# A change to a kernel

A Trainium2 kernel in raw Bass. Each change is traced through the code before it is run; then its result is given, and at the end why.

## The inputs

From the reference program:

~~~python
D_MODEL = 1024
BATCH = 1
SEQ = 512
DEPTH = 2
GRID_W = 64
CTX_LEN = 256
BRANCH = 256
MIX_WIDTH = 4 * BRANCH
CONV_K = 3
ATT_HEADS = 4
ATT_KV_HEADS = 2
HEAD_DIM = 64
ROPE_THETA = 10000.0
Q_BLOCK = 128
HG_HEADS = 4
HG_DK = BRANCH // HG_HEADS
HG_DV = BRANCH // HG_HEADS
HG_CHUNK = 64
FN_GROUPS = 4
FN_DIM = BRANCH // FN_GROUPS
EPS = 1e-6
IN_SPLITS = (256, 256, 256, 256,
             256, 128, 128, 256,
             256, 256, 256, 256, 256,
             256, 256)
IN_COLS = 3584
DEPTH_2 = 1
MEM_LEN = 256
ATTN_HEADS = 8
ATTN_KV_HEADS = 2
ATTN_HEAD_DIM = 64
ATTN_GROUP = ATTN_HEADS // ATTN_KV_HEADS
WINDOW = 128
ATTN_BLOCK = 128
DN_HEADS = 4
DN_HEAD_K = 128
DN_HEAD_V = 128
DN_CONV = 5
DN_CHUNK = 64
N_DIRS = 2
CROSS_HEADS = 4
CROSS_HEAD_DIM = D_MODEL // CROSS_HEADS
D_FF = -(-8 * D_MODEL // (3 * 256)) * 256
ATTN_WIDTH = ATTN_HEADS * ATTN_HEAD_DIM
DN_WIDTH = DN_HEADS * DN_HEAD_V
MIX_WIDTH_2 = ATTN_WIDTH + DN_WIDTH
_drawn_inputs = setup_inputs
def setup_inputs(seed=0):
    out = dict(first_inputs(seed))
    for name, value in second_inputs(seed + 1).items():
        if name != "x":
            out[name + "_2"] = value
    return out
def setup_inputs(seed=0):
    import zlib
    import numpy as np
    out = dict(_drawn_inputs(seed))
    spreads = {}
    factors = {'ctx': 6.41,
     'q_norm_g': 8.0,
     'k_norm_g': 8.0,
     'hgrn_lb': 4.22,
     'hgrn_norm_g': 2.711,
     'g_dn_out_2': 4.08,
     'attn_sink_2': 41.129,
     'g_mix_post_2': 3.407,
     'g_cross_pre_2': 4.478,
     'g_mem_2': 2.889,
     'g_cross_post_2': 12.92,
     'g_ffn_pre_2': 10.842,
     'g_ffn_post_2': 22.671}
    for name, (base, spread) in spreads.items():
        noise = np.random.default_rng([zlib.crc32(name.encode()), seed]).standard_normal(out[name].shape)
        drawn = base * np.exp(spread * noise) if base else spread * noise
        out[name] = __import__('jax').numpy.asarray(drawn.astype(out[name].dtype))
    for name, factor in factors.items():
        out[name] = (out[name] * factor).astype(out[name].dtype)
    return out
~~~

## The kernel

This version passes the check below. Parts that the changes do not touch are left out, as marked.

~~~python
from contextlib import ExitStack
import numpy as np
import concourse.bass as bass
from concourse import mybir
F32 = mybir.dt.float32
F32R = mybir.dt.float32r
I32 = mybir.dt.int32
ALU = mybir.AluOpType
ACT = mybir.ActivationFunctionType
AX = mybir.AxisListType
P = 128
D = 1024
# ... lines 13 to 15 left out
CH = 128
NCH, NLAT = TOK // CH, LAT // CH
EPS = 1e-6
DEPTH = 2
HD = 64
RING = 5
CHUNK = KT * P
HG_LEVELS = 6
# ... lines 24 to 31 left out
N_MOD = 3 * KT
MOD_FIRST = 2 * KT
N_GATE = N_MOD - MOD_FIRST
FOURIER_CHUNKS = {0: NLAT // 2 + 1, 1: NLAT // 2}
def chunk_plan():
    at, plan = 0, {}
# ... lines 38 to 63 left out
    at, out = 0, {}
# ... lines 65 to 68 left out
CONST_COLS, N_CONST = table([("ident", P), ("ones", P), ("pick", 2), ("pad", 62), ("ones_head", P), ("rot_pair", P), ("cos", LAT), ("sin", LAT),
# ... lines 70 to 80 left out
    at, plan = 0, {}
# ... lines 82 to 92 left out
def build(nc, tokens, mem, positions, weights, const_d, const2_d, par_d, out):
    with ExitStack() as ctx:
        def sb(name, shape, dt=F32):
            return ctx.enter_context(nc.sbuf_tensor(name, shape, dt))
        def sem(name):
            return ctx.enter_context(nc.semaphore(name))
# ... lines 99 to 118 left out
        wide_ps = ctx.enter_context(nc.psum_tensor("wide_ps", [P, 2, 1024], F32))
        pair_ps = ctx.enter_context(nc.psum_tensor("pair_ps", [P, 1024], F32))
        duo_ps = ctx.enter_context(nc.psum_tensor("duo_ps", [P, 1024], F32))
        xn_t = xn[:, :].rearrange("p (k t) -> p k t", k=KT)
        cst = {n: const[:, a:b] for n, (a, b) in CONST_COLS.items()}
# ... lines 124 to 127 left out
        row_max, neg_max, row_sum, row_inv = (small[:, 168 + 8 * n:176 + 8 * n] for n in range(4))
# ... lines 129 to 151 left out
        dve_chain, act_chain, pool_chain = sem("dve_chain"), sem("act_chain"), sem("pool_chain")
# ... lines 153 to 171 left out
        at_s, at_max, at_exp, at_p, at_pt_ps, at_pt, at_o_ps, at_out = (
            sem(n) for n in ("at_s", "at_max", "at_exp", "at_p", "at_pt_ps", "at_pt", "at_o_ps", "at_out"))
# ... lines 174 to 197 left out
        def keys_of(c):
            return (0, TOK) if c < NLAT else (LAT, TOK)
        ATT0 = {0: 0, 1: len(att_pairs(0))}
        ATT_TURNS = [3 if c < NLAT else 1 for ly in range(DEPTH) for _, c in att_pairs(ly)]
        TURN0 = [sum(ATT_TURNS[0:p]) for p in range(len(ATT_TURNS) + 1)]
        level_count = lambda ly, j, l, d: ((2 * ly + j) * HG_LEVELS + l) * 2 + d + 1
        qk_square, qk_root, qk_turned = root, qe_2[:, :], state_flat
        SILU_TILES = list(HQ) + [t + j for t in (HZ, AZ, FZ, CZ) for j in range(2)]
        def qk_tiles(ly):
            return [(AQ, width(ly, AQ)), (AQ + 1, width(ly, AQ)), (AK, TOK)]
        def hg_order(d):
# ... lines 209 to 214 stand in the diff
        ft_buf = xn[:, 2 * TOK:2 * TOK + 12 * 2 * P].rearrange("p (t f) -> p t f", f=2 * P)
        def ft_groups(ly):
            return [(s, j, 2 * g) for s in (0, 1)[:2 - ly] for j in range(2) for g in range((NLAT, 2)[s] // 2)]
        ft_units = lambda ly: [(s, j) for s in (0, 1)[:2 - ly] for j in range(2)]
        FT_GROUP0 = {0: 0, 1: len(ft_groups(0))}
        ft_group_count = lambda s, j: (2, 4, 5, 6)[2 * s + j]
        ft_bank = lambda s, j: (duo_ps, pair_ps)[s][:, 512 * j:512 * j + 512]
        ft_group_bank = lambda g: (pair_ps[:, :], wide_ps[:, 1, :])[g % 4 // 2][:, 512 * (g % 2):512 * (g % 2) + 512]
# ... lines 223 to 226 left out
        mod_ps = [duo_ps[:, 512 + 2 * N_MOD * ly:512 + 2 * N_MOD * (ly + 1)] for ly in range(DEPTH)]
        def mod_row_ps(ly, b):
            if ly == 0 and b < 4:
                return wide_ps[:, b % 2, 0:2 * P]
            if ly == 0 and b < KT:
                return pair_ps[:, 512 * (b % 2):512 * (b % 2) + 2 * P]
            return duo_ps[:, 768:1024]
        first_mod_ps = lambda b: duo_ps[:, 512 * (1 - b % 2):512 * (1 - b % 2) + 2 * MOD_FIRST]
# ... lines 235 to 262 left out
        tile_2 = place(22 * LAT).rearrange("p (n t) -> p n t", t=LAT)
# ... lines 264 to 310 left out
        row_max2, neg_max2, row_sum2, row_inv2, sink_e = (small[:, 212 + 4 * n:216 + 4 * n] for n in range(5))
# ... lines 312 to 359 left out
        WIN = [(i, c) for i in range(4) for c in range(NLAT)]
        win_bank = lambda n, r: wide_ps[:, n % 2, 512 * r:512 * r + 512]
        win_turned = pair_ps[:, :].rearrange("p (r t) -> p r t", r=2)
        win_stat = lambda v, n: v[:, 2 * (n % 2):2 * (n % 2) + 2]
        CROSS = [(hd, c) for hd in range(4) for c in range(NLAT)]
        def window_keys(c):
            a, b = max(c - 1, 0), min(c + 2, NLAT)
            return a * P, b * P, (a - c + 1) * P, (b - c + 1) * P
# ... lines 368 to 374 left out
        w_s, w_max, w_exp, w_p, w_pt_ps, w_pt, w_o_ps, w_out_s = (
            sem(n) for n in ("w_s", "w_max", "w_exp", "w_p", "w_pt_ps", "w_pt", "w_o_ps", "w_out"))
# ... lines 377 to 395 left out
        def _(sp):
# ... lines 397 to 412 left out
            with sp.Fori(0, turns) as turn:
                for s in range(RING):
                    sp.wait_ge(chunk_used, turn * RING + (lead - RING + s + 1))
                    sp.dma_start(ring[:, s, :], weights[turn * RING + (lead + s)]).then_inc(landed[s], 16)
# ... lines 417 to 425 left out
        def _(pool):
            def link(ins):
                pool_count[0] += 1
                ins.then_inc(pool_chain, 1)
                pool.wait_ge(pool_chain, pool_count[0])
# ... lines 431 to 449 left out
            def split_mix(ly):
# ... lines 451 to 456 left out
                pool.wait_ge(at_out, ATT0[ly] + len(att_pairs(ly)) // 2)
# ... lines 458 to 506 left out
            for n, c in enumerate(DN_CHUNKS):
                for d in range(2):
                    qk = dn_qk(dn_unit(d, chunk_at(d, c)))
                    pool.tensor_tensor(qk, qk, cst2[f"tri{d}"].unsqueeze(1).broadcast_to([P, 4, CH]), ALU.mult).then_inc(dn_qk_ready, 1)
# ... lines 511 to 520 left out
            pool.wait_ge(w_out_s, len(WIN))
# ... lines 522 to 535 left out
        def _(act):
            act_count = [0]
            def link(ins):
                act_count[0] += 1
                ins.then_inc(act_chain, 1)
                act.wait_ge(act_chain, act_count[0])
# ... lines 542 to 549 left out
            def inverse_root(dst, src, scale, done):
                logs_and_exps()
                link(act.activation(dst, src, ACT.Ln, bias=eps[:, 0:1], scale=scale))
                act.activation(dst, dst, ACT.Exp, scale=-0.5).then_inc(done, 1)
# ... lines 554 to 577 left out
            def evacuate(stage, tile, chunks, w, dst, func=ACT.Copy, rows=P, bank=None, at=0):
# ... lines 579 to 583 left out
                act.activation(dst, wide_ps[0:rows, g % 2 if bank is None else bank, at:at + w], func).then_inc(evacuated, 1)
# ... lines 585 to 606 left out
            def modulate(ly):
                for k in range(KT):
                    act.wait_ge(mod_ready, (2 * (k + 1), 2 * KT + 2)[ly])
                    act.wait_ge(scaled, 8 * ly + k + 1)
                    for s, (a, b) in enumerate(pieces(TOK)):
                        act.activation(xn_t[:, k, a:b], xn_t[:, k, a:b], ACT.Identity, bias=mod[:, ly, k, s:s + 1],
                                       scale=mod_scale[:, ly, k, s:s + 1]).then_inc(xn_ready, 1)
# ... lines 614 to 618 left out
            def lower_bounds():
                act.wait_ge(lb_ready, 1)
                act.activation(lb, lb_e, other(ACT.Sigmoid)).then_inc(lb_ready, 1)
                act.activation(lb_rest, lb_e, other(ACT.Sigmoid), scale=-1.0).then_inc(lb_ready, 1)
            def gates(ly, j, d):
                f, k, one = hg_f(d), hg_k(j, d), slice(2 * d + j, 2 * d + j + 1)
                ins = act.activation(f, k, other(ACT.Sigmoid))
                if ly == 0:
                    act.activation(k, k, ACT.Sigmoid, scale=-1.0).then_inc(hg_gate, 1)
# ... lines 628 to 631 left out
                act.activation(k, k, ACT.Copy, scale=lb_rest[:, one]).then_inc(hg_gate, 1)
# ... lines 633 to 660 left out
            def values_by_token(ly, j):
# ... lines 662 to 664 left out
                act.activation(hg_v, duo_ps[:, 0:TOK].rearrange("p (c f) -> p c f", c=NCH), ACT.Copy).then_inc(vt_ready, 1)
# ... lines 666 to 695 left out
            def attention_exps(ly, n):
                p, (a, b) = ATT0[ly] + n, keys_of(att_pairs(ly)[n][1])
                for r in range(2):
                    m = 2 * p + r
                    act.wait_ge(at_max, m + 1)
                    act.activation(pair_probs(p)[:, r * (b - a):(r + 1) * (b - a)], wide_ps[:, r, a:b], ACT.Exp,
                                   bias=neg_max[:, m % 4:m % 4 + 1], scale=HD ** -0.5,
                                   accum_out=row_sum[:, m % 4:m % 4 + 1]).then_inc(at_exp, 1)
            def attention(ly):
                act.wait_ge(vt_ps, 3 * ly + 3)
                act.activation(v_tok, pair_ps[:, 0:TOK].rearrange("p (c f) -> p c f", c=NCH), ACT.Copy).then_inc(vt_ready, 1)
# ... lines 707 to 723 stand in the diff
                if p >= 2:
                    act.wait_ge(at_o_ps, p - 1)
                act.activation(pair_probs_t(p)[:, 512 * q:512 * q + 512], turn_bank(g), ACT.Copy).then_inc(at_pt, 1)
            def fourier_copy(ly, g):
                act.wait_ge(ft_a_ps, FT_GROUP0[ly] + g + 1)
# ... lines 729 to 733 left out
            def output(ly):
                act.wait_ge(mod_ready, 2 * KT + 3)
                for n in range(KT):
# ... lines 737 to 753 left out
                    for s, (a, b) in enumerate(pieces(w)):
                        ins = act.activation(resid[:, n % 2, a:b], wide_ps[:, g % 2, a:b], ACT.Copy,
                                             scale=mod[:, ly, 2 * KT + n, s:s + 1])
# ... lines 757 to 860 left out
            def first_gate_steps():
                act.wait_ge(gate_step, G_SUM)
                logs_and_exps()
                act.activation(beta, ab[:, :, 8:16], ACT.Exp, scale=-1.0).then_inc(gate_step, 1)
                link(act.activation(g_soft, g_tok, ACT.Abs))
                link(act.activation(g_soft, g_soft, ACT.Exp, scale=-1.0))
                act.activation(g_soft, g_soft, ACT.Ln, bias=1.0).then_inc(gate_step, 1)
                act.activation(a_exp, prm["a_log"], ACT.Exp).then_inc(gate_step, 1)
            weight_leads("proj_2", 1)
            evacuate("ab_2", 0, PLAN["ab_2"] + 1, LAT, ab_rows, rows=32)
            for t in range(22):
# ... lines 872 to 875 left out
                if t == CUM_TILE + 1:
                    act.wait_ge(gate_step, G_CUM)
                    logs_and_exps()
                    act.activation(g_exp, g_neg, ACT.Exp, scale=-1.0).then_inc(gate_step, 1)
# ... lines 880 to 882 left out
                if 0 <= q < 12:
                    act.wait_ge(cv_sum, q + 1)
                    act.activation(tile_2[:, DQ2 + q, :], conv_y[q % 2], other(ACT.Silu)).then_inc(cv_ready, 1)
                n = t - DQ2 - 3
                if 0 <= n < 8:
# ... lines 888 to 890 left out
                    act.activation(l2_square[:, n % 2, :], tile_2[:, DQ2 + n, :], ACT.Square).then_inc(l2_sq, 1)
# ... lines 892 to 898 left out
            act.activation(v_tok[:, 0:NLAT, :], duo_ps[:, 0:LAT].rearrange("p (c f) -> p c f", c=NLAT), ACT.Copy).then_inc(v2_ready, 1)
            def window_transposed(n):
                a, b, _, _ = window_keys(WIN[n][1])
                act.wait_ge(w_pt_ps, n + 1)
                if n >= 2:
                    act.wait_ge(w_o_ps, n - 1)
                act.activation(probs_t(n)[:, 0:2 * (b - a)].rearrange("p (r t) -> p r t", r=2), win_turned[:, :, 0:b - a],
                               ACT.Copy).then_inc(w_pt, 1)
            for n in range(len(WIN) + 2):
# ... lines 908 to 911 left out
                a, b, _, _ = window_keys(WIN[n][1])
                act.wait_ge(w_max, n + 1)
                for r in range(2):
                    p = probs(n)[:, r * (b - a):(r + 1) * (b - a)]
                    one = slice(2 * (n % 2) + r, 2 * (n % 2) + r + 1)
                    act.activation(p, p, ACT.Exp, bias=neg_max2[:, one], accum_out=row_sum2[:, one]).then_inc(w_exp, 1)
                act.activation(win_stat(sink_e, n), win_stat(sink_e, n), ACT.Exp).then_inc(w_exp, 1)
# ... lines 919 to 924 left out
            for n, c in enumerate(DN_CHUNKS):
                for d in range(2):
# ... lines 927 to 936 left out
                    if c != chunk_at(d, 0):
                        if d and n >= 2:
                            act.wait_ge(dn_qg, DN_GROWN[n - 2])
                        act.activation(q_grow(0, c) if d == 0 else dn_grow(n), ps, ACT.Exp).then_inc(dn_grown, 1)
                    act.activation(s_decay[:, c, 4 * d:4 * d + 4], ps[:, :, last], ACT.Exp).then_inc(dn_g_used, 1)
                    act.wait_ge(act_chain, done)
                    act.activation(e, e, ACT.Exp, scale=-1.0).then_inc(dn_e_ready, 1)
# ... lines 944 to 951 left out
            for v in (tri_across, tri_straight):
                act.activation(v, zero[:, 0:1].broadcast_to([P, 2048]), ACT.Copy).then_inc(tri_placed, 1)
            for n in range(2):
                act.wait_ge(dn_p_ps, n + 1)
                act.activation(dn_corner(n), dn_bank(6 + n), ACT.Copy, scale=-1.0).then_inc(dn_p, 1)
# ... lines 957 to 985 left out
            def gained_leads(n, gain, before, stage):
                weight_leads(stage, 2)
                for k in range(KT):
                    act.wait_ge(x_ready, before + k + 1)
                    act.activation(as_r(lead_tile(k)[:, 0:LAT]), x_2[:, k, :], ACT.Copy, scale=prm[gain][:, k:k + 1]).then_inc(norm_lead, 1)
# ... lines 991 to 996 left out
            for m in range(len(CROSS) + 2):
# ... lines 998 to 1002 left out
                if m < len(CROSS):
                    one = slice(m % 4, m % 4 + 1)
# ... lines 1005 to 1007 left out
                    act.activation(probs(m)[:, 0:CTX], quad(m)[:, 0:CTX], ACT.Exp, bias=neg_max2[:, one],
                                   scale=256 ** -0.5, accum_out=row_sum2[:, one]).then_inc(c_exp, 1)
            closed("co", N_CROSS_POST, 1, "gu")
            gained_leads(N_FFN_PRE, "g_ffn_pre", KT, "gu")
            for t in range(44):
                if t:
                    leads_after("gu", t, "down")
                if t % 2 == 0:
                    act.wait_ge(evacuated, EVAC["gu"] + t + 1)
                    act.activation(tile_2[:, t // 2, :], tile_2[:, t // 2, :], other(ACT.Silu)).then_inc(ffn_gate, 1)
# ... lines 1018 to 1025 left out
            for i, (a, b) in enumerate(TOKEN_HALVES):
                act.wait_ge(last_half, i + 1)
                act.activation(y_2[:, KT - 1, a:b], wide_ps[:, g % 2, 512 * i:512 * i + b - a], ACT.Copy).then_inc(evacuated, 1)
# ... lines 1029 to 1035 left out
        def _(dve):
            dve_count = [0]
            def link(ins):
                dve_count[0] += 1
                ins.then_inc(dve_chain, 1)
                dve.wait_ge(dve_chain, dve_count[0])
            def modulation(ly):
                dve.wait_ge(mod_turned, len(MOD_BLOCKS))
                bias = prm["b_mod"][:, ly * N_MOD:(ly + 1) * N_MOD].unsqueeze(2).broadcast_to([P, N_MOD, 2])
                dve.tensor_tensor(mod[:, ly], mod_ps[ly].rearrange("p (n s) -> p n s", s=2), bias, ALU.add).then_inc(mod_ready, 1)
# ... lines 1046 to 1049 left out
            def first_modulation(b):
                dve.wait_ge(mod_turned, b + 1)
                bias = prm["b_mod"][:, b:b + KT + 1:KT].unsqueeze(2).broadcast_to([P, 2, 2])
                dve.tensor_tensor(mod[:, 0, b:b + KT + 1:KT], first_mod_ps(b).rearrange("p (n s) -> p n s", s=2)[:, b:b + KT + 1:KT], bias, ALU.add).then_inc(mod_ready, 1)
                dve.wait_ge(mod_ready, 2 * b + 1)
                dve.scalar_tensor_tensor(out=mod_scale[:, 0, b], in0=mod[:, 0, KT + b], scalar=1.0,
                                         in1=prm["norm_g"][:, b:b + 1].broadcast_to([P, 2]), op0=ALU.add, op1=ALU.mult).then_inc(mod_ready, 1)
            def first_gates():
                dve.wait_ge(mod_turned, len(MOD_BLOCKS))
                bias = prm["b_mod"][:, MOD_FIRST:N_MOD].unsqueeze(2).broadcast_to([P, N_GATE, 2])
# ... lines 1060 to 1081 left out
            def level(ly, j, l):
                w, b = width(ly, HQ[0]), 1 << l
                cols = 32 * len(chunk_list(ly))
                for d in range(2):
# ... lines 1086 to 1107 left out
                    dve.tensor_tensor(k, k, first(f, mine).broadcast_to([P, TOK // (2 * b), b]), ALU.mult).then_inc(lev_ready, 1)
# ... lines 1109 to 1125 left out
            def diagonal(ly, j):
# ... lines 1127 to 1129 left out
                dve.tensor_tensor(v, duo_ps[:, 0:w], v, ALU.mult).then_inc(hg_t, 1)
            def hgrn_out(ly, j):
# ... lines 1132 to 1135 left out
                o = proj[:, HI[j], 0:w].rearrange("p (c a t) -> p c a t", a=2, t=HD)
                ps = pair_ps[:, :].rearrange("p (a x) -> p a x", a=2)[:, :, 0:w // 2].rearrange("p a (c t) -> p c a t", t=HD)
# ... lines 1138 to 1147 left out
            def queries_keys(ly):
                for n, (t, w) in enumerate(qk_tiles(ly)):
# ... lines 1150 to 1155 left out
                    link(dve.tensor_tensor(qk_turned[:, 0:LAT], duo_ps[:, 0:LAT], cst["sin"], ALU.mult))
                    link(dve.tensor_tensor(x[:, 0:LAT], x[:, 0:LAT], cst["cos"], ALU.mult))
                    dve.tensor_tensor(x[:, 0:LAT], x[:, 0:LAT], qk_turned[:, 0:LAT], ALU.add).then_inc(qk_ready, 1)
            def attention_max(ly, n):
                p, (a, b) = ATT0[ly] + n, keys_of(att_pairs(ly)[n][1])
                for r in range(2):
                    m = 2 * p + r
                    one = slice(m % 4, m % 4 + 1)
                    dve.wait_ge(at_s, p + 1)
                    link(dve.tensor_reduce(row_max[:, one], wide_ps[:, r, a:b], AX.X, ALU.max))
                    dve.tensor_scalar(neg_max[:, one], row_max[:, one], -HD ** -0.5, None, ALU.mult).then_inc(at_max, 1)
            def attention(ly):
                pairs = att_pairs(ly)
# ... lines 1169 to 1182 stand in the diff
                        fourier_gate(ly, *ft_units(ly)[n - 1])
                    if n >= 3:
# ... lines 1185 to 1191 stand in the diff
                dve.wait_ge(ft_free, 4 * ly + 2 * s + j + 1)
                dve.tensor_tensor(fz, ft_sums(s, j), fz, ALU.mult).then_inc(ft_out, 1)
            def fourier(ly):
                for s, j in ft_units(ly):
                    h, y, t = ft_half(s), ft_bank(s, j), ft_sums(s, j)
                    back = bass.AP(tensor=t.tensor, offset=t.offset + 2 * h - 1, ap=[t.ap[0], [-1, h - 1]])
# ... lines 1198 to 1249 left out
            for ly in range(DEPTH):
# ... lines 1251 to 1289 left out
                dve.wait_ge(at_out, ATT0[ly] + len(att_pairs(ly)))
# ... lines 1291 to 1308 left out
            def half_turn():
# ... lines 1310 to 1312 left out
                turn = 2 * np.pi
# ... lines 1314 to 1358 left out
            dve.tensor_tensor(g_tok, ab[:, :, 0:8], prm["dt_bias"].unsqueeze(1).broadcast_to([P, NLAT, 8]), ALU.add).then_inc(gate_step, 1)
            dve.wait_ge(rope_table, 1)
            for n in range(5):
# ... lines 1362 to 1369 left out
                if n == 2:
                    dve.wait_ge(gate_step, G_CUM_PS)
                    for d in range(2):
                        dve.tensor_scalar(g_neg[:, :, 4 * d:4 * d + 4], duo_ps[:, 16 * d:16 * d + 16].rearrange("p (c n) -> p c n", c=NLAT),
# ... lines 1374 to 1377 left out
            for q in range(12):
                x, y = tile_2[:, DQ2 + q, :], conv_y[q % 2]
# ... lines 1380 to 1396 left out
            for n in range(len(WIN) + 4):
                if n < len(WIN):
                    i, c = WIN[n]
                    a, b, ma, mb = window_keys(c)
# ... lines 1401 to 1403 left out
                    for r in range(2):
                        one = slice(2 * (n % 2) + r, 2 * (n % 2) + r + 1)
                        link(dve.tensor_tensor_reduce(probs(n)[:, r * (b - a):(r + 1) * (b - a)], win_bank(n, r)[:, 0:b - a],
                                                      cst2["window"][:, ma:mb], HD ** -0.5, sinks[:, i, r:r + 1], ALU.add, ALU.max,
                                                      row_max2[:, one]))
                    link(dve.tensor_scalar(win_stat(neg_max2, n), win_stat(row_max2, n), -1.0, None, ALU.mult))
# ... lines 1410 to 1428 stand in the diff
                for d in range(2):
                    u = dn_unit(d, chunk_at(d, c))
                    last = CH - 1 if d == 0 else 0
                    kk, kq, e = by_head(dn_bank(2 + n % 2)), by_head(dn_bank(4 + n % 2)), dn_e(n, d)
                    dve.wait_ge(dn_kq_ps, n + 1)
                    dve.wait_ge(dn_e_ready, 2 * n + d + 1)
# ... lines 1435 to 1444 left out
            def squares_solved():
                dve.wait_ge(tri_placed, TRI_COPIED)
                dve.wait_ge(tri_turned, TRI_TURNED)
                link(dve.tensor_tensor(tri_pack, tri_pack, cst2["strict"].unsqueeze(1).broadcast_to([P, SQ, SQ]), ALU.mult))
                link(dve.transpose(tri_solve, tri_pack.rearrange("p m c -> p c m")))
                link(dve.memset(o_flat[:, 1024:2048:SQ + 1], 1.0))
                for j in range(1, SQ - 1):
# ... lines 1452 to 1454 left out
                    link(dve.tensor_tensor(tmp, tri_solve[:, j, j + 1:SQ].unsqueeze(1).broadcast_to([P, j, left]),
                                           tri_solve[:, 0:j, j:j + 1].broadcast_to([P, j, left]), ALU.mult))
                    link(dve.tensor_tensor(rows, rows, tmp, ALU.add))
                for n, (to, frm) in enumerate(((tri_across, tri_solve.rearrange("p c r -> p r c")), (tri_straight, tri_solve))):
                    dve.wait_ge(tri_placed, TRI_COPIED + n + 1)
                    for g, run in enumerate(SQUARE):
                        at = SQ * (g % 2)
                        dve.transpose(to[run].rearrange("p (m t) -> p t m", t=HD)[:, at:at + SQ, :], frm[run]).then_inc(tri_turned, 1)
            def half_masked(p):
                d = p % 2
                mask = cst2[f"inv{d}"].unsqueeze(1).broadcast_to([P, 8, HD])
                to_8 = lambda v: v.rearrange("p (n t) -> p n t", t=HD)
# ... lines 1467 to 1587 left out
            for m in range(len(CROSS) + 4):
                if m < len(CROSS):
                    one = slice(m % 4, m % 4 + 1)
                    dve.wait_ge(c_s, m + 1)
                    link(dve.tensor_reduce(row_max2[:, one], quad(m)[:, 0:CTX], AX.X, ALU.max))
                    dve.tensor_scalar(neg_max2[:, one], row_max2[:, one], -256 ** -0.5, None, ALU.mult).then_inc(c_max, 1)
                if 1 <= m <= len(CROSS):
                    n = m - 1
                    one = slice(n % 4, n % 4 + 1)
                    dve.wait_ge(c_exp, n + 1)
                    link(dve.reciprocal(row_inv2[:, one], row_sum2[:, one]))
                    dve.tensor_scalar(probs(n)[:, 0:CTX], probs(n)[:, 0:CTX], row_inv2[:, one], None, ALU.mult).then_inc(c_p, 1)
                if m >= 4:
# ... lines 1601 to 1603 left out
                    dve.tensor_copy(o_c[:, 2 * hd:2 * hd + 2, c * CH:(c + 1) * CH],
                                    duo_ps[:, 512 * (n % 2):512 * (n % 2) + 256].rearrange("p (e t) -> p e t", e=2)).then_inc(c_out, 1)
# ... lines 1606 to 1608 left out
            for t in range(22):
# ... lines 1610 to 1615 left out
                dve.tensor_tensor(tile_2[:, t, :], tile_2[:, t, :], up_2[t % 2], ALU.mult).then_inc(ffn_ready, 1)
# ... lines 1617 to 1629 left out
        def _(pe):
# ... lines 1631 to 1699 left out
            def last_close(half):
# ... lines 1701 to 1705 left out
                pe.matmul(ps, cst["ones"], squares(N_FFN_POST)[:, 1, a:b], start=False, stop=True).then_inc(sq_used, 1)
# ... lines 1707 to 1810 left out
            def scores(ly, j, l, d):
# ... lines 1812 to 1821 left out
                for c in chunk_list(ly):
                    for a, tokens_half in enumerate(HALF):
                        for r, rows in enumerate(HALF):
                            last = pe.matmul(score_bank(d, r)[tokens_half, 32 * c:32 * c + 32], hg_k(j, d)[rows, chunk_cols(c, a)],
                                             halves(hg_q(d)[rows, chunk_cols(c, a)], 1 << l)[:, :, 1 - d, :], start=True, stop=True,
                                             skip_group_check=True)
# ... lines 1828 to 1837 left out
            def carried(ly, j):
# ... lines 1839 to 1847 left out
                for a in range(2):
                    last = pe.matmul(out_bank(a)[:, 0:64], zero[0:1, :], cst["cos"][0:1, 0:64], start=False, stop=True,
                                     skip_group_check=True)
# ... lines 1851 to 1903 left out
            def query_key_sums(ly, tile):
# ... lines 1905 to 1907 left out
                if 1 <= n <= 3:
# ... lines 1909 to 1911 left out
                        pe.wait_ge(qk_ready, m)
                    pe.matmul(duo_ps[:, 0:LAT], cst["rot_pair"], proj[:, qk_tiles(ly)[n - 1][0], 0:LAT], start=True, stop=True).then_inc(qk_rot, 1)
                if n <= 2:
                    t, w = qk_tiles(ly)[n]
                    m = 3 * ly + n
                    pe.wait_ge(qk_sq, m + 1)
# ... lines 1918 to 1923 stand in the diff
                    for r in range(2):
                        rows = slice(64 * r, 64 * r + 64)
                        last = pe.matmul(wide_ps[:, r, a:b], proj[rows, AQ + i, c * CH:(c + 1) * CH],
                                         proj[rows, AK, a:b], start=True, stop=True)
# ... lines 1928 to 1935 stand in the diff
                    if n == 1:
                        pe.wait_ge(ft_free, (4, 6)[ly])
# ... lines 1938 to 1952 stand in the diff
                        if n >= 4:
                            pe.wait_ge(at_out, p - 3)
                        for t in range((b - a) // P):
                            for r in range(2):
                                at = r * (b - a) + t * P
                                last = pe.matmul(duo_ps[64 * r:64 * r + 64, 512 * (p % 2):512 * (p % 2) + CH],
                                                 v_tok[:, a // P + t, 64 * r:64 * r + 64], pair_probs_t(p - 2)[:, at:at + P],
                                                 start=t == 0, stop=t == (b - a) // P - 1, skip_group_check=True)
                        last.then_inc(at_o_ps, 1)
            def fourier(ly):
                chunk = PLAN[f"dft{ly}"]
                first = FT_GROUP0[ly]
                for g, (s, j, t0) in enumerate(ft_groups(ly)):
# ... lines 1966 to 1968 left out
                    for e in range(2):
                        last = pe.matmul(ft_group_bank(g)[:, 2 * P * e:2 * P * e + 2 * P],
                                         proj[:, FU + j, lo + (t0 + e) * P:lo + (t0 + e + 1) * P], cst["dft_ch"], start=True, stop=True)
# ... lines 1972 to 1974 left out
                for s in (0, 1)[:2 - ly]:
                    n_t, h = (NLAT, 2)[s], ft_half(s)
                    for j in range(2):
                        pe.wait_ge(ft_a, first + ft_group_count(s, j))
                        for tt in range(n_t):
# ... lines 1980 to 1982 left out
                            pe.matmul(ft_bank(s, j)[:, 0:h + 1], a[:, 0:P], wt[:, base:base + h + 1], start=tt == 0, stop=False,
                                      skip_group_check=True)
                            last = pe.matmul(ft_bank(s, j)[:, h + 1:2 * h], a[:, P:2 * P], wt[:, base + h + 1:base + 2 * h], start=False,
                                             stop=tt == n_t - 1, skip_group_check=True)
# ... lines 1987 to 1994 left out
                        else:
                            pe.matmul(ft_bank(s, j)[:, 0:64], zero[0:1, :], cst["cos"][0:1, 0:64], start=False, stop=True,
                                      skip_group_check=True).then_inc(ft_y_ps, 1)
# ... lines 1998 to 2111 left out
            for t in range(22):
# ... lines 2113 to 2124 left out
                if 0 <= n < 5:
# ... lines 2126 to 2130 left out
                    pe.matmul(pair_ps[:, 512 * (n % 2):512 * (n % 2) + LAT], cst2["rot_half"], tile_2[:, n, :], start=True,
                              stop=True).then_inc(rp_rot, 1)
                n = t - 11
                if 0 <= n < 8:
# ... lines 2135 to 2139 left out
                    pe.matmul(pair_ps[:, 512 * (n % 2):512 * (n % 2) + LAT], cst["ones"], l2_square[:, n % 2, :], start=True,
# ... lines 2141 to 2146 left out
            for c in range(NLAT):
                last = pe.transpose(duo_ps[:, c * CH:(c + 1) * CH], tile_2[:, AV2, c * CH:(c + 1) * CH], cst["ident"])
# ... lines 2149 to 2151 left out
            for n in range(len(WIN) + 3):
                if n < len(WIN):
                    i, c = WIN[n]
                    a, b, _, _ = window_keys(c)
                    if n >= 2:
                        pe.wait_ge(w_max, n - 1)
                    for r in range(2):
                        rows = slice(64 * r, 64 * r + 64)
                        last = pe.matmul(win_bank(n, r)[:, 0:b - a], tile_2[rows, i, c * CH:(c + 1) * CH], tile_2[rows, AK2, a:b],
                                         start=True, stop=True)
                    last.then_inc(w_s, 1)
# ... lines 2163 to 2169 stand in the diff
                        for t in range((b - a) // P):
# ... lines 2171 to 2176 stand in the diff
                    a, b, _, _ = window_keys(c)
                    pe.wait_ge(w_pt, m + 1)
                    if m >= 2:
                        pe.wait_ge(w_out_s, m - 1)
                    for t in range((b - a) // P):
                        for r in range(2):
                            at = r * (b - a) + t * P
                            last = pe.matmul(duo_ps[64 * r:64 * r + 64, 512 * (m % 2):512 * (m % 2) + CH],
                                             v_tok[:, a // P + t, 64 * r:64 * r + 64], probs_t(m)[:, at:at + P],
                                             start=t == 0, stop=t == (b - a) // P - 1, skip_group_check=True)
                    last.then_inc(w_o_ps, 1)
            def four(out_ap, lhs, rhs, **flags):
# ... lines 2189 to 2191 left out
            pe.wait_ge(w_out_s, len(WIN))
            pe.wait_ge(l2_ready, 8)
            pe.wait_ge(gate_step, G_DONE)
            for n, c in enumerate(DN_CHUNKS):
                run = slice(c * CH, (c + 1) * CH)
                wide = lambda v: v.broadcast_to([P, P])
# ... lines 2198 to 2203 left out
                four(by_head(dn_bank(2 + n % 2)), lambda hd: tile_2[:, DK2 + hd, run], lambda hd: tile_2[:, DK2 + hd, run])
                four(by_head(dn_bank(4 + n % 2)), lambda hd: tile_2[:, DK2 + hd, run], lambda hd: tile_2[:, DQ2 + hd, run]).then_inc(dn_kq_ps, 1)
                if n:
                    pe.wait_ge(dn_tok, n)
                for hd in range(4):
                    pe.transpose(by_head(dn_bank(6))[:, hd, :], tile_2[:, DK2 + hd, run], cst["ident"])
                for hd in range(4):
                    last = pe.transpose(by_head(dn_bank(7))[:, hd, :], tile_2[:, DV2 + hd, run], cst["ident"])
                last.then_inc(dn_tok_ps, 1)
            def half_products(p):
# ... lines 2214 to 2218 left out
                for m in range(8):
                    for rows in HALF:
                        last = pe.matmul(dn_bank(p % 2)[rows, HD * m:HD * m + HD], dn_lower(2 * p + m // 4)[rows, m % 4, rows],
                                         dn_inv_t(p)[rows, HD * m:HD * m + HD], start=True, stop=True, skip_group_check=True)
                last.then_inc(dn_y_ps, 1)
            def inverse_products(p):
# ... lines 2225 to 2231 left out
                for m in range(8):
# ... lines 2233 to 2236 left out
                    for rows in HALF:
                        last = pe.matmul(halves(dn_bank(4 + p % 2)[rows, at], SQ)[:, :, 1 - side, :], dn_half(p)[rows, at],
                                         halves(dn_inv(p)[rows, at], SQ)[:, :, 1 - side, :], start=True, stop=True,
                                         skip_group_check=True)
# ... lines 2241 to 2262 left out
            for s in range(NLAT):
                at = [chunk_at(d, s) for d in range(2)]
                run = [slice(c * CH, (c + 1) * CH) for c in at]
                if s:
                    for d in range(2):
                        pe.wait_ge(dn_s, 2 * s + d - 1)
                        four(by_head(dn_bank(d)), lambda hd: tile_2[:, DK2 + hd, run[d]], lambda hd: s_dn[:, d, hd, :]).then_inc(dn_ks_ps, 1)
                    pe.wait_ge(dn_qg, DN_GROWN[NLAT - 1])
                    for d in range(2):
                        pe.wait_ge(dn_o, 2 * s + d - 1)
                        for hd in range(4):
                            pe.matmul(by_head(dn_bank(6 + d))[:, hd, :], s_dn[:, d, hd, :], q_grow(d, at[d])[:, hd, :], start=hd == 0, stop=False,
                                      skip_group_check=True)
# ... lines 2276 to 2289 left out
                for d in range(2):
                    u = dn_unit(d, s)
                    pe.wait_ge(dn_v, 2 * s + d + 1)
                    for hd in range(4):
                        last = pe.matmul(by_head(dn_bank(6 + d))[:, hd, :], dn_vn(d)[:, hd, :], dn_qk(u)[:, hd, :], start=s == 0, stop=True,
                                         skip_group_check=True)
# ... lines 2296 to 2413 left out
def level_masks(back):
    t = np.arange(HD)
    one = np.concatenate([half_mask(1 << l, back)[0:HD, 0:HD][:, ((t >> l) & 1) == (0 if back else 1)] for l in range(HG_LEVELS)], 1)
# ... lines 2417 to 2423 left out
def constants():
# ... lines 2425 to 2432 left out
    pairs = [(64 * h + 2 * i, 64 * h + 2 * i + 1) for h in range(2) for i in range(32)]
# ... lines 2434 to 2456 left out
    for ly in range(DEPTH):
# ... lines 2458 to 2510 left out
~~~

## The check

Each version is built for the chip and then run in the instruction-level simulator with its race detector on. The run must end, and the outputs must be finite and agree with the reference within bounds. A version can fail by a data race, a semaphore race, a deadlock, NaN or inf, wrong values, a read of memory that it has not written, or a refusal by the build. The simulator fills memory that was never written with NaN and refuses most reads of bytes that still belong to an earlier tile. The race detector takes semaphore waits and drains, with what follows from them, as order. Queue order serves between TensorE's matmuls and transposes, except in the row-tile case below; on another engine it does not order a compute instruction's write after an earlier compute instruction's read, whatever the distance. It also counts as data races, when nothing orders them, two engines on one PSUM bank and 32-partition quadrant, reads included; two matmuls from different row tiles of one tiling mode into one bank and quadrant; and two Pool instructions in which different Q7 cores both read or both write the same 16 partitions, the cores being counted from each operand's start partition. A wait on an engine's compute instruction covers its earlier compute instructions. Most reads of SBUF or PSUM bytes last written under another tensor's name are refused, padding included.

## Change 1, to the kernel above

~~~diff
--- before.py
+++ after.py
@@ -209,6 +209,7 @@
             return list(range(2 * NCH))[::-1] if d else [8, 9, 10, 11, 0, 1, 2, 3, 4, 5, 6, 7]
         pair_probs = lambda p: xn[:, 2 * TOK * (p % 2):2 * TOK * (p % 2) + 2 * TOK]
         pair_probs_t = lambda p: work[:, 2 * (p % 2):2 * (p % 2) + 2].rearrange("p n t -> p (n t)")
+        inverse_rows = lambda p: duo_ps[:, 512 * (p % 2) + CH * (1 + p // 2 % 2):512 * (p % 2) + CH * (2 + p // 2 % 2)]
         turn_bank = lambda g: pair_ps[:, 512 * (g % 2):512 * (g % 2) + 512]
         probs = lambda m: xn[:, TOK * (m % 3):TOK * (m % 3) + TOK]
         probs_t = lambda m: xn[:, TOK * (3 + m % 2):TOK * (4 + m % 2)]
@@ -707,17 +708,12 @@
                 pairs = att_pairs(ly)
                 for n in range(1, len(pairs) + 1):
                     p = ATT0[ly] + n
-                    turned_copy(p - 1, 0)
-                    for r in range(2):
-                        if n < len(pairs):
-                            a, b = keys_of(pairs[n][1])
-                            m = 2 * p + r
-                            act.wait_ge(at_max, m + 1)
-                            act.activation(pair_probs(p)[:, r * (b - a):(r + 1) * (b - a)], wide_ps[:, r, a:b], ACT.Exp,
-                                           bias=neg_max[:, m % 4:m % 4 + 1], scale=HD ** -0.5,
-                                           accum_out=row_sum[:, m % 4:m % 4 + 1]).then_inc(at_exp, 1)
-                        if r + 1 < ATT_TURNS[p - 1]:
-                            turned_copy(p - 1, r + 1)
+                    for q in range(min(2, ATT_TURNS[p - 1])):
+                        turned_copy(p - 1, q)
+                    if n < len(pairs):
+                        attention_exps(ly, n)
+                    if ATT_TURNS[p - 1] == 3:
+                        turned_copy(p - 1, 2)
             def turned_copy(p, q):
                 g = TURN0[p] + q
                 act.wait_ge(at_pt_ps, g + 1)
@@ -1169,14 +1165,9 @@
                 for n in range(1, len(pairs) + 3):
                     p = ATT0[ly] + n
                     if n <= len(pairs):
-                        a, b = keys_of(pairs[n - 1][1])
-                        for r in range(2):
-                            m = 2 * p - 2 + r
-                            one = slice(m % 4, m % 4 + 1)
-                            prob = pair_probs(p - 1)[:, r * (b - a):(r + 1) * (b - a)]
-                            dve.wait_ge(at_exp, m + 1)
-                            link(dve.reciprocal(row_inv[:, one], row_sum[:, one]))
-                            dve.tensor_scalar(prob, prob, row_inv[:, one], None, ALU.mult).then_inc(at_p, 1)
+                        both = slice(2 * ((p - 1) % 2), 2 * ((p - 1) % 2) + 2)
+                        dve.wait_ge(at_exp, 2 * p)
+                        dve.reciprocal(row_inv[:, both], row_sum[:, both]).then_inc(at_p, 1)
                     if n < len(pairs):
                         attention_max(ly, n)
                     if n <= len(ft_units(ly)):
@@ -1185,7 +1176,8 @@
                         i, c = pairs[n - 3]
                         az = proj[:, AZ + i, c * CH:(c + 1) * CH]
                         dve.wait_ge(at_o_ps, p - 2)
-                        dve.tensor_tensor(az, duo_ps[:, 512 * ((p - 3) % 2):512 * ((p - 3) % 2) + CH], az, ALU.mult).then_inc(at_out, 1)
+                        link(dve.tensor_tensor(az, duo_ps[:, 512 * ((p - 3) % 2):512 * ((p - 3) % 2) + CH], az, ALU.mult))
+                        dve.tensor_tensor(az, inverse_rows(p - 3), az, ALU.mult).then_inc(at_out, 1)
             def fourier_gate(ly, s, j):
                 a, b = ((0, LAT), (LAT, TOK))[s]
                 fz = proj[:, FZ + j, a:b]
@@ -1410,19 +1402,18 @@
                     dve.tensor_tensor(win_stat(sink_e, n), win_stat(neg_max2, n), sinks[:, i, :], ALU.add).then_inc(w_max, 1)
                 if 1 <= n <= len(WIN):
                     m = n - 1
-                    a, b, _, _ = window_keys(WIN[m][1])
                     dve.wait_ge(w_exp, 3 * m + 3)
                     link(dve.tensor_tensor(win_stat(row_sum2, m), win_stat(row_sum2, m), win_stat(sink_e, m), ALU.add))
-                    link(dve.reciprocal(win_stat(row_inv2, m), win_stat(row_sum2, m)))
-                    for r in range(2):
-                        one = slice(2 * (m % 2) + r, 2 * (m % 2) + r + 1)
-                        p = probs(m)[:, r * (b - a):(r + 1) * (b - a)]
-                        dve.tensor_scalar(p, p, row_inv2[:, one], None, ALU.mult).then_inc(w_p, 1)
+                    if m >= 3:
+                        dve.wait_ge(w_o_ps, m - 2)
+                    dve.reciprocal(win_stat(row_inv2, m), win_stat(row_sum2, m)).then_inc(w_p, 1)
                 if n >= 4:
                     m = n - 4
                     i, c = WIN[m]
                     dve.wait_ge(w_o_ps, m + 1)
-                    dve.tensor_copy(tile_2[:, i, c * CH:(c + 1) * CH], duo_ps[:, 512 * (m % 2):512 * (m % 2) + CH]).then_inc(w_out_s, 1)
+                    o = tile_2[:, i, c * CH:(c + 1) * CH]
+                    link(dve.tensor_copy(o, duo_ps[:, 512 * (m % 2):512 * (m % 2) + CH]))
+                    dve.tensor_tensor(o, inverse_rows(m), o, ALU.mult).then_inc(w_out_s, 1)
             def heads(v):
                 return v.unsqueeze(2).broadcast_to([P, 4, CH])
             def lower_and_products(n, c):
@@ -1918,6 +1909,11 @@
                     for a, b in pieces(w):
                         last = pe.matmul(pair_ps[:, a:b], cst["ones_head"], qk_square[:, a:b], start=True, stop=True)
                     last.then_inc(qk_ms, 1)
+            def rows_reciprocal(v, p):
+                for r in range(2):
+                    at = 2 * (p % 2) + r
+                    pe.matmul(inverse_rows(p)[64 * r:64 * r + 64], v[:, at:at + 1].broadcast_to([P, HD]), cst["ident"], start=True, stop=True,
+                              skip_group_check=True)
             def attention_scores(ly, n):
                 i, c = att_pairs(ly)[n]
                 for a, b in ([(0, LAT)] if c < NLAT else []) + [(LAT, TOK)]:
@@ -1928,8 +1924,20 @@
                 last.then_inc(at_s, 1)
             def attention(ly):
                 pairs = att_pairs(ly)
+                def turn(p, q):
+                    g = TURN0[p] + q
+                    pe.wait_ge(at_exp, 2 * p + 1 if q == 0 and ATT_TURNS[p] == 3 else 2 * p + 2)
+                    if g >= 2:
+                        pe.wait_ge(at_pt, g - 1)
+                    for t in range(4):
+                        last = pe.transpose(turn_bank(g)[:, t * P:(t + 1) * P],
+                                            pair_probs(p)[:, 512 * q + t * P:512 * q + (t + 1) * P], cst["ident"])
+                    last.then_inc(at_pt_ps, 1)
                 for n in range(1, len(pairs) + 2):
                     p = ATT0[ly] + n
+                    ahead = 1 < n <= len(pairs) and ATT_TURNS[p - 1] == 3
+                    if ahead:
+                        turn(p - 1, 0)
                     if n < len(pairs):
                         pe.wait_ge(at_exp, 2 * p)
                         attention_scores(ly, n)
@@ -1938,15 +1946,12 @@
                         by_token(proj[:, AV, :], pair_ps, vt_ps)
                         pe.wait_ge(vt_ready, 3 * ly + 3)
                     if n <= len(pairs):
-                        for q in range(ATT_TURNS[p - 1]):
-                            g = TURN0[p - 1] + q
-                            pe.wait_ge(at_p, 2 * p - 1 if q == 0 and ATT_TURNS[p - 1] == 3 else 2 * p)
-                            if g >= 2:
-                                pe.wait_ge(at_pt, g - 1)
-                            for t in range(4):
-                                last = pe.transpose(turn_bank(g)[:, t * P:(t + 1) * P],
-                                                    pair_probs(p - 1)[:, 512 * q + t * P:512 * q + (t + 1) * P], cst["ident"])
-                            last.then_inc(at_pt_ps, 1)
+                        for q in range(ahead, ATT_TURNS[p - 1]):
+                            turn(p - 1, q)
+                        pe.wait_ge(at_p, p)
+                        if n >= 5:
+                            pe.wait_ge(at_out, p - 4)
+                        rows_reciprocal(row_inv, p - 1)
                     if n >= 2:
                         a, b = keys_of(pairs[n - 2][1])
                         pe.wait_ge(at_pt, TURN0[p - 1])
@@ -2163,7 +2168,7 @@
                 if 2 <= n <= len(WIN) + 1:
                     m = n - 2
                     a, b, _, _ = window_keys(WIN[m][1])
-                    pe.wait_ge(w_p, 2 * m + 2)
+                    pe.wait_ge(w_exp, 3 * m + 2)
                     if m:
                         pe.wait_ge(w_pt, m)
                     for r in range(2):
@@ -2171,6 +2176,10 @@
                             at = r * (b - a) + t * P
                             last = pe.transpose(win_turned[:, r, t * P:(t + 1) * P], probs(m)[:, at:at + P], cst["ident"])
                     last.then_inc(w_pt_ps, 1)
+                    pe.wait_ge(w_p, m + 1)
+                    if m >= 4:
+                        pe.wait_ge(w_out_s, m - 3)
+                    rows_reciprocal(row_inv2, m)
                 if n >= 3:
                     m = n - 3
                     i, c = WIN[m]
~~~

### Trace

Step 1. Hunks in order.
- New `inverse_rows(p)`: `duo_ps` bank p%2, columns 128..255 or 256..383 by p//2%2.
- ACT attention: same copies and exps, with turns 0 and 1 copied before both exps and turn 2 after.
- DVE attention: probabilities are no longer scaled. One reciprocal of two columns increments `at_p` once per pair.
- DVE output: product of `duo_ps` and az, then product with `inverse_rows(p - 3)`.
- DVE window: the same scheme with `row_inv2` and `w_p`, plus a new wait on `w_o_ps`.
- PE `rows_reciprocal`: two matmuls into `inverse_rows`.
- PE attention: `turn` helper, turn 0 moved ahead of the scores, waits on `at_exp`, then `at_p`, `at_out` and the new matmuls.
- PE window: transposes wait on `w_exp`, then `w_p`, `w_out_s` and the new matmuls.

Step 2. Is the mathematics of the new matmul right? lhsT is `v[:, at:at + 1].broadcast_to([P, HD])`, K=128 and M=64. rhs is `ident`. The result is out[m, n] = v[n], the reciprocal of token n on 64 rows for head r. The attention output is [64r.., tokens], so multiplying elementwise by it matches the removed per-token scale. The operands are SBUF inputs and the output is PSUM, with start partition 0 or 64. That is legal, and both matmuls use all rows of the array, so no row-tile issue arises.

Step 3. Columns of the statistics. `both` = 2*((p-1)%2)..+2. The old index was m%4 with m = 2(p-1)+r, and for p=3 that is 0,1, which equals `both`. `rows_reciprocal` uses 2*(p%2)+r on pair p-1. These agree. In the window, `win_stat` uses 2*(n%2), which also agrees.

Step 4. Is `row_inv` overwritten while PE still reads it? At n, DVE writes the slot of pair p-3 again, after `at_exp` >= 2p. The exps of pair p-1 come after ACT's `turned_copy(p - 2, 0)`, which waits for a transpose issued after `rows_reciprocal` of pair p-3. A wait covers earlier PE instructions, so this is ordered. In the window, `if m >= 3: dve.wait_ge(w_o_ps, m - 2)` covers output m-3, issued at PE iteration m. `rows_reciprocal(m-2)` was also issued at PE iteration m, before that output, so it is covered.

Step 5. Turn 0 ahead of the scores: does it read finished probabilities? With 3 turns, each head has 768 columns. Turn 0 reads 0..511, all in head 0, and waits `at_exp` >= 2(p-1)+1. Turn 1 reads 512..1023 and waits for both heads. For the probability buffer, exps of pair p overwrite pair p-2. ACT copied pair p-2's last turn in its iteration n-1, which followed PE's reading. Ordered.

Step 6. Could the reordered waits lock? Take n=2, three turns. PE `turn(1,0)` has g=3 and needs `at_pt` >= 2, which ACT gives before the exps of pair 1. Then the scores of pair 2 need `at_exp` >= 4. Turn 1 has g=4 and needs `at_pt` >= 3, given after the exps of pair 1. `at_p` >= 2 needs only `at_exp` >= 4. ACT's exps of pair 2 need `at_max` >= 6, for which DVE needs `at_s` >= 3, already issued. No cycle is visible.

Step 7. Accumulation bits. The new matmul has `start=True`, which by the Trainium skill's PSUM page clears the bits of the whole bank in the written quadrants. Does it interrupt an open output group? At n it goes to bank (p-1)%2, and the following output group of pair p-2 goes to bank p%2 and is issued whole. Pair p-1's own group starts later with `start=t == 0` and leaves the data in columns 128 and up intact. No group is broken.

Step 8. Is the bank shared with another engine at that moment? Take layer 0, so p = n, at n=3. PE calls `rows_reciprocal(row_inv, 2)`, writing `duo_ps` bank 0, columns 256..383, all four quadrants. Pair 0's output is in bank 0, columns 0..127, written by PE at n=2 with `at_o_ps` = 1. DVE reads it in its iteration n=3 with `dve.wait_ge(at_o_ps, p - 2)` and `duo_ps[:, 512 * ((p - 3) % 2)...]`, then reads `inverse_rows(0)` in the same bank. The increment is `at_out` to 1.

Waits before PE's write at n=3: `at_p` >= 3, `at_exp` >= 6 and `at_pt` for the turns. `if n >= 5: pe.wait_ge(at_out, p - 4)` is absent here.

DVE's order in iteration 3 is reciprocal with `at_p` = 3, then `attention_max`, then the gate, then the two reads of bank 0. So `at_p` = 3 fires before the reads.

Step 9. Does an indirect chain close it? Turn q=2 of pair 2 waits `at_pt` for its turn 0, which ACT copies after `at_pt_ps` and `at_o_ps` >= 1. Neither involves DVE's reads. The exps of pair 3 wait for `at_max` from DVE iteration 3, which is still ahead of the reads. The output group waits `at_out` >= p-3 only from n=4, and comes after the new matmul. No chain exists. The columns differ, but the check counts bank and quadrant.

Step 10. A middle trip, n=6. PE writes pair 5 into bank 1 with `at_out` >= 2, so pairs 0 and 1 are finished. DVE in iteration 6 reads pair 3 in bank 1, needing `at_out` = 4 to be finished. Through `at_p` >= 6, DVE's iteration 5 (pair 2) is covered, yet pair 3 is not. The wait protects the column slot reused after four pairs and leaves the bank reused after two.

Step 11. Window, m=4. PE at n=6 writes bank 0, waiting `w_p` >= 5 (DVE iteration 5) and `w_out_s` >= 1. DVE in iteration 6 reads output 2 in bank 0 after `w_o_ps` >= 3, incremented at PE n=5. Nothing orders the two, so the same conflict recurs.

Step 12. Remaining places. `inverse_rows` is written before each DVE read, since `at_o_ps` or `w_o_ps` of that pair comes from a later PE instruction. DVE's read after write of az and of `o` is held by `link`. The window transposes wait `w_exp` >= 3m+2, which covers both heads' exps. At n=1 `ft_free` is waited before bank 0 is written. The lines of `by_token` and part of `fourier` are left out and decide nothing here.

Step 13. The values would come out right apart from the conflict, and no deadlock or illegal operand was found. The first fault met is the PE write of pair 2's reciprocal rows against the DVE reads of pair 0 in `duo_ps` bank 0, unordered from n=3 on. The forecast is a data race of the PSUM bank kind.

Verdict before the run: it fails with a data race (chance of passing: 7 in 100).

### Result

The version failed with a data race.

~~~text
PsumBankConflict: PSUM bank conflict (core 0): DVE READ(duo_ps) and the earlier PE WRITE(duo_ps) both use PSUM bank 6, partitions 0-31, and nothing orders them: the earlier instruction is PE instruction #2566 and engine DVE is only synchronized with PE instructions through #2557.
Prior Instruction I-9026 :  PE Matmult wait:S[at_p]>=3 out=[dt.float32@duo_ps_set+256:[[1024, 64], [1, 128]]] in=[dt.float32@const_sb_set:[[2240, 128], [1, 128]], dt.float32@small_set+192:[[520, 128], [0, 64]]] start_tensor_calc=True stop_tensor_calc=True tile_size=(128, 64) tile_position=(0, 0) 
Current Instruction I-3718 : DVE TensorTensor wait:S[at_o_ps]>=1 out=[dt.float32@proj_set+10752:[[21504, 128], [1, 128]]] in=[dt.float32@duo_ps_set:[[1024, 128], [1, 128]], dt.float32@proj_set+10752:[[21504, 128], [1, 128]]] op=AluOpType.mult  update:S[dve_chain]++1
~~~

## Trying a fix

Step 8 found this: the prior matmul waits for `at_p` >= 3 and writes `duo_ps` from column 256, while DVE's product waits for `at_o_ps` >= 1 and reads from column 0, both in PSUM bank 6. The waits must cover bank reuse after two pairs; step 11's window needs the same.

~~~diff
--- before.py
+++ after.py
@@ -1950,6 +1950,6 @@
                             turn(p - 1, q)
                         pe.wait_ge(at_p, p)
-                        if n >= 5:
-                            pe.wait_ge(at_out, p - 4)
+                        if n >= 3:
+                            pe.wait_ge(at_out, p - 2)
                         rows_reciprocal(row_inv, p - 1)
                     if n >= 2:
@@ -2178,6 +2178,6 @@
                     last.then_inc(w_pt_ps, 1)
                     pe.wait_ge(w_p, m + 1)
-                    if m >= 4:
-                        pe.wait_ge(w_out_s, m - 3)
+                    if m >= 2:
+                        pe.wait_ge(w_out_s, m - 1)
                     rows_reciprocal(row_inv2, m)
                 if n >= 3:
~~~

Pair p-1 now waits until pair p-3 has been read out of the bank, and window m waits for window m-2. The risk is deadlock: the DVE iteration concerned needs outputs from the previous PE iteration and scores issued earlier in the same one, so no cycle appears. `at_p` covers older DVE reads at a layer's first pairs. Left-out window lines and a fault hidden behind the first remain small risks. Chance of passing: 90 in 100.

The patched version passed the check.

The run confirms that the patched version ends with no race, deadlock or wrong value; it was not run on a chip. It cures the fault: the rows wait for the bank's previous reads. The window hunk was not tested alone. One overlap is given up: the next output group, though in the other bank, now queues behind `at_out` >= p - 2. In attention, raising `at_p` after DVE's reads could also serve, untested.

## Why change 1 failed

The rule comes from the stated check: two engines on one bank and quadrant conflict, whatever the columns. Before the change `at_out >= p - 3` protected the output group, PE's writer here. The Trainium skill's PSUM page measured the same on trn2: a TensorE write overlapping a VectorE read raises `PSUM_COLLISION`, and colliding reads mostly get wrong data. A chip would be harmed whenever the two overlap in time (not run).

The trace in hindsight. The forecast was right, and its cause is the reported one. Steps 8 and 9 decided it, and both hold. The run bears out the finding of step 9 that no indirect chain orders the two.

The window conflict of step 11 was not shown by a run of its own. It already arises at m = 2, where PE at n = 4 writes bank 0 while DVE's iteration 4 reads output 0. The patched version closes it with `pe.wait_ge(w_out_s, m - 1)`. Step 12 left `by_token` and part of `fourier` open as left-out lines, and the fault did not rest on them.

To carry over. When a change adds a matmul into spare columns of a PSUM bank that another engine reads or writes, check that each of that engine's accesses to the bank and quadrant is ordered before or after the matmul, not just its accesses to those columns.
